# Stick-breaking attention: the sums over later key blocks are formed on GpSimd and shared by fewer, narrower matmuls

A Trainium2 kernel in raw Bass, reviewed for correctness before it was run.

## The reference

~~~python
import math
import jax, jax.numpy as jnp
from jax import lax
import numpy as np
D_MODEL = 1024
BATCH = 1
SEQ = 512
DEPTH = 1
EPS = 1e-6
A_GROUPS = 8
A_GROUP_DIM = D_MODEL // A_GROUPS
A_WIDTH = A_GROUPS * A_GROUP_DIM
CHUNK = 128
B_HEADS = 8
B_HEAD_DIM = D_MODEL // 16
B_V_DIM = 2 * B_HEAD_DIM
QK_WIDTH = B_HEADS * 2 * B_HEAD_DIM
B_WIDTH = B_HEADS * B_V_DIM
Q_BLOCK = 128
IN_COLS = 2 * A_WIDTH + 2 * QK_WIDTH + B_WIDTH
N_GROUPS = 4
EXPERTS_PER_GROUP = 8
N_EXPERTS = N_GROUPS * EXPERTS_PER_GROUP
TOP_K = 2
D_EXPERT = D_MODEL // 4
MOE_BLOCK = 128
def rmsnorm(x, g):
    xf = x.astype(jnp.float32)
    r = lax.rsqrt(jnp.mean(xf * xf, axis=-1, keepdims=True) + EPS)
    return (xf * r).astype(x.dtype) * g
def chunked_spatial_gating(u, v, g_v, w_s, b_s):
    bsz, s, _ = u.shape
    nc = s // CHUNK
    v = rmsnorm(v.reshape(bsz, s, A_GROUPS, A_GROUP_DIM), g_v)
    v = v.reshape(bsz, nc, CHUNK, A_GROUPS, A_GROUP_DIM)
    causal = jnp.tril(jnp.ones((CHUNK, CHUNK), dtype=bool))
    ws = jnp.where(causal[None], w_s, 0.0)
    z = jnp.einsum('gts,bcsgd->bctgd', ws, v) + b_s.T[None, None, :, :, None]
    return u * z.reshape(bsz, s, A_WIDTH)
def diff_attention(q, k, v, lam, slopes):
    bsz, nh, _, s, hd = q.shape
    nb = s // Q_BLOCK
    key_pos = jnp.arange(s)
    scale = hd ** -0.5
    def block(i):
        start = i * Q_BLOCK
        qb = lax.dynamic_slice_in_dim(q, start, Q_BLOCK, axis=3)
        sc = jnp.einsum('bhcqd,bhckd->bhcqk', qb, k,
                        preferred_element_type=jnp.float32) * scale
        q_pos = start + jnp.arange(Q_BLOCK)
        dist = (q_pos[:, None] - key_pos[None, :]).astype(jnp.float32)
        alibi = -slopes[:, None, None] * jnp.abs(dist)[None]
        sc = jnp.where((dist >= 0)[None, None, None], sc + alibi[None, :, None], -jnp.inf)
        p = jax.nn.softmax(sc, axis=-1)
        a = p[:, :, 0] - lam * p[:, :, 1]
        return jnp.einsum('bhqk,bhkd->bhqd', a.astype(v.dtype), v)
    out = lax.map(block, jnp.arange(nb))
    return out.transpose(1, 2, 0, 3, 4).reshape(bsz, nh, s, v.shape[-1])
def hierarchical_moe(h, w_rg, b_rg, w_re, b_re, w1, w3, w2):
    bsz, s, d = h.shape
    t = h.reshape(-1, d)
    n_tok = t.shape[0]
    g_prob = jax.nn.softmax((t @ w_rg + b_rg).astype(jnp.float32), axis=-1)
    g_gate, g_idx = lax.top_k(g_prob, 1)
    e_logits = (t @ w_re + b_re).astype(jnp.float32).reshape(n_tok, N_GROUPS, EXPERTS_PER_GROUP)
    e_logits = jnp.take_along_axis(e_logits, g_idx[:, :, None], axis=1)[:, 0]
    e_w, e_idx = lax.top_k(jax.nn.softmax(e_logits, axis=-1), TOP_K)
    e_w = e_w / jnp.sum(e_w, axis=-1, keepdims=True)
    weight = g_gate * e_w
    expert_id = g_idx * EXPERTS_PER_GROUP + e_idx
    combine = jnp.sum(jax.nn.one_hot(expert_id, N_EXPERTS, dtype=jnp.float32)
                      * weight[..., None], axis=1)
    def expert_block(args):
        tk, c = args
        hid = jax.nn.silu(jnp.einsum('td,edf->tef', tk, w1)) * jnp.einsum('td,edf->tef', tk, w3)
        hid = hid * c[:, :, None].astype(hid.dtype)
        return jnp.einsum('tef,efd->td', hid, w2)
    y = lax.map(expert_block, (t.reshape(-1, MOE_BLOCK, d),
                               combine.reshape(-1, MOE_BLOCK, N_EXPERTS)))
    return y.reshape(bsz, s, d)
def first_inputs(seed: int = 0) -> dict:
    key = jax.random.key(seed)
    ks = jax.random.split(key, 32)
    f32 = jnp.float32
    L, D = DEPTH, D_MODEL
    def nrm(k, shape, scale):
        return jax.random.normal(k, shape, f32) * scale
    def gain(k, shape):
        return 1.0 + 0.02 * jax.random.normal(k, shape, f32)
    return {
        "x": jax.random.normal(ks[0], (BATCH, SEQ, D), f32),
        "norm1_g": gain(ks[1], (L, D)),
        "w_in": nrm(ks[2], (L, D, IN_COLS), D ** -0.5),
        "v_norm_g": gain(ks[3], (L, A_GROUPS, A_GROUP_DIM)),
        "w_s": nrm(ks[4], (L, A_GROUPS, CHUNK, CHUNK), CHUNK ** -0.5),
        "b_s": 1.0 + 0.02 * jax.random.normal(ks[5], (L, A_GROUPS, CHUNK), f32),
        "q_norm_g": gain(ks[6], (L, B_HEAD_DIM)),
        "k_norm_g": gain(ks[7], (L, B_HEAD_DIM)),
        "lambda_q1": nrm(ks[8], (L, B_HEAD_DIM), 0.1),
        "lambda_k1": nrm(ks[9], (L, B_HEAD_DIM), 0.1),
        "lambda_q2": nrm(ks[10], (L, B_HEAD_DIM), 0.1),
        "lambda_k2": nrm(ks[11], (L, B_HEAD_DIM), 0.1),
        "sub_norm_g": gain(ks[12], (L, B_V_DIM)),
        "w_up_a": nrm(ks[13], (L, A_WIDTH, D), A_WIDTH ** -0.5),
        "w_up_b": nrm(ks[14], (L, B_WIDTH, D), B_WIDTH ** -0.5),
        "w_gate": nrm(ks[15], (L, D, 2 * D), D ** -0.5),
        "b_gate": nrm(ks[16], (L, 2 * D), 0.02),
        "w_out": nrm(ks[17], (L, D, D), D ** -0.5),
        "norm2_g": gain(ks[18], (L, D)),
        "w_rg": nrm(ks[19], (L, D, N_GROUPS), D ** -0.5),
        "b_rg": nrm(ks[20], (L, N_GROUPS), 0.01),
        "w_re": nrm(ks[21], (L, D, N_EXPERTS), D ** -0.5),
        "b_re": nrm(ks[22], (L, N_EXPERTS), 0.01),
        "w1": nrm(ks[23], (L, N_EXPERTS, D, D_EXPERT), D ** -0.5),
        "w3": nrm(ks[24], (L, N_EXPERTS, D, D_EXPERT), D ** -0.5),
        "w2": nrm(ks[25], (L, N_EXPERTS, D_EXPERT, D), D_EXPERT ** -0.5),
    }
def first_block(x, norm1_g, w_in, v_norm_g, w_s, b_s, q_norm_g, k_norm_g,
              lambda_q1, lambda_k1, lambda_q2, lambda_k2, sub_norm_g,
              w_up_a, w_up_b, w_gate, b_gate, w_out, norm2_g,
              w_rg, b_rg, w_re, b_re, w1, w3, w2):
    bsz, s, d = x.shape
    slopes = jnp.exp2(-8.0 * (jnp.arange(B_HEADS) + 1) / B_HEADS)
    splits = [A_WIDTH, 2 * A_WIDTH, 2 * A_WIDTH + QK_WIDTH, 2 * A_WIDTH + 2 * QK_WIDTH]
    for l in range(DEPTH):
        lam_init = 0.8 - 0.6 * math.exp(-0.3 * l)
        h = rmsnorm(x, norm1_g[l])
        proj = h @ w_in[l]
        u, v_a, q, k, v_b = jnp.split(proj, splits, axis=-1)
        y_a = chunked_spatial_gating(u, v_a, v_norm_g[l], w_s[l], b_s[l])
        q = rmsnorm(q.reshape(bsz, s, B_HEADS, 2, B_HEAD_DIM), q_norm_g[l]).transpose(0, 2, 3, 1, 4)
        k = rmsnorm(k.reshape(bsz, s, B_HEADS, 2, B_HEAD_DIM), k_norm_g[l]).transpose(0, 2, 3, 1, 4)
        vb = v_b.reshape(bsz, s, B_HEADS, B_V_DIM).transpose(0, 2, 1, 3)
        lam = (jnp.exp(jnp.sum(lambda_q1[l].astype(jnp.float32) * lambda_k1[l].astype(jnp.float32)))
               - jnp.exp(jnp.sum(lambda_q2[l].astype(jnp.float32) * lambda_k2[l].astype(jnp.float32)))
               + lam_init)
        o = diff_attention(q, k, vb, lam, slopes)
        o = rmsnorm(o, sub_norm_g[l]) * (1.0 - lam_init)
        y_b = o.transpose(0, 2, 1, 3).reshape(bsz, s, B_WIDTH)
        gates = jax.nn.sigmoid(h @ w_gate[l] + b_gate[l])
        g_a, g_b = jnp.split(gates, 2, axis=-1)
        merged = g_a * (y_a @ w_up_a[l]) + g_b * (y_b @ w_up_b[l])
        x = x + merged @ w_out[l]
        h2 = rmsnorm(x, norm2_g[l])
        x = x + hierarchical_moe(h2, w_rg[l], b_rg[l], w_re[l], b_re[l], w1[l], w3[l], w2[l])
    return x
CHUNK_2 = 64
SB_BLOCK = 128
DN_HEADS = 4
DN_DK = 128
DN_DV = 128
DN_CONV = 4
SB_HEADS = 8
SB_DH = 64
DN_WIDTH = DN_HEADS * DN_DV
SB_WIDTH = SB_HEADS * SB_DH
N_BRANCH = 2
A_QKV1 = 2 * DN_HEADS * DN_DK + DN_WIDTH
A_Z1 = A_QKV1 + DN_WIDTH
A_B1 = A_Z1 + DN_HEADS
A_A1 = A_B1 + DN_HEADS
B_QKV1 = A_A1 + 3 * SB_WIDTH
B_Z1 = B_QKV1 + SB_WIDTH
G1 = B_Z1 + N_BRANCH * D_MODEL
PROJ_WIDTH = G1
def _rms(x, gain):
    xf = x.astype(jnp.float32)
    return xf * lax.rsqrt(jnp.mean(xf * xf, axis=-1, keepdims=True) + EPS) * gain.astype(jnp.float32)
def _l2n(x):
    return x * lax.rsqrt(jnp.sum(x * x, axis=-1, keepdims=True) + EPS)
def _causal_dwconv(u, w):
    k_len, c = w.shape
    return lax.conv_general_dilated(u, w[:, None, :].astype(u.dtype), window_strides=(1,),
                                    padding=[(k_len - 1, 0)],
                                    dimension_numbers=('NWC', 'WIO', 'NWC'),
                                    feature_group_count=c)
def _gated_delta_rule(q, k, v, g, beta):
    b, s, h, dk = q.shape
    dv = v.shape[-1]
    n = s // CHUNK_2
    def blocks(t):
        return jnp.moveaxis(t.reshape(b, n, CHUNK_2, h, -1), 3, 1)
    q = blocks(q) * dk ** -0.5
    k = blocks(k)
    v = blocks(v)
    g = jnp.moveaxis(g.reshape(b, n, CHUNK_2, h), 3, 1)
    beta = jnp.moveaxis(beta.reshape(b, n, CHUNK_2, h), 3, 1)
    gc = jnp.cumsum(g, axis=-1)
    causal = jnp.tril(jnp.ones((CHUNK_2, CHUNK_2), dtype=bool))
    strict = jnp.tril(jnp.ones((CHUNK_2, CHUNK_2), dtype=bool), -1)
    decay = jnp.exp(jnp.where(causal, gc[..., :, None] - gc[..., None, :], -jnp.inf))
    kk = jnp.einsum('bhnid,bhnjd->bhnij', k, k)
    m = jnp.where(strict, beta[..., :, None] * kk * decay, 0.0)
    eye = jnp.eye(CHUNK_2, dtype=m.dtype)
    rhs = jnp.concatenate([beta[..., None] * v,
                           beta[..., None] * k * jnp.exp(gc)[..., None]], axis=-1)
    sol = lax.linalg.triangular_solve(eye + m, rhs, left_side=True, lower=True, unit_diagonal=True)
    u, w = sol[..., :dv], sol[..., dv:]
    qk = jnp.where(causal, jnp.einsum('bhnid,bhnjd->bhnij', q, k) * decay, 0.0)
    q_dec = q * jnp.exp(gc)[..., None]
    k_dec = k * jnp.exp(gc[..., -1:] - gc)[..., None]
    g_end = jnp.exp(gc[..., -1])
    def step(state, inp):
        qk_c, qd_c, kd_c, u_c, w_c, ge_c = inp
        v_new = u_c - jnp.einsum('bhck,bhkv->bhcv', w_c, state)
        o = (jnp.einsum('bhck,bhkv->bhcv', qd_c, state)
             + jnp.einsum('bhij,bhjv->bhiv', qk_c, v_new))
        state = state * ge_c[..., None, None] + jnp.einsum('bhck,bhcv->bhkv', kd_c, v_new)
        return state, o
    xs = tuple(jnp.moveaxis(t, 2, 0) for t in (qk, q_dec, k_dec, u, w, g_end))
    state0 = jnp.zeros((b, h, dk, dv), q.dtype)
    _, o = lax.scan(step, state0, xs)
    return jnp.transpose(o, (1, 0, 3, 2, 4)).reshape(b, s, h, dv)
def _stick_breaking(q, k, v):
    _, _, s, d = q.shape
    scale = d ** -0.5
    outs = []
    for blk in range(s // SB_BLOCK):
        q0 = blk * SB_BLOCK
        end = q0 + SB_BLOCK
        z = jnp.einsum('bhqd,bhkd->bhqk', q[:, :, q0:end], k[:, :, :end]) * scale
        qi = q0 + jnp.arange(SB_BLOCK)[:, None]
        kj = jnp.arange(end)[None, :]
        mask = kj < qi
        log_keep = jnp.where(mask, jax.nn.log_sigmoid(-z), 0.0)
        rest = lax.cumsum(log_keep, axis=3, reverse=True) - log_keep
        a = jnp.where(mask, jnp.exp(jax.nn.log_sigmoid(z) + rest), 0.0)
        outs.append(jnp.einsum('bhqk,bhkd->bhqd', a, v[:, :, :end]))
    return jnp.concatenate(outs, axis=2)
def _layer(x, norm_gain, w_in, b_gate, conv_w, a_log, dt_bias, dn_out_gain,
           sb_q_gain, sb_k_gain, w_up_a, w_up_b, w_out):
    f32 = jnp.float32
    b, s, _ = x.shape
    xn = _rms(x, norm_gain).astype(x.dtype)
    proj = jnp.einsum('bsd,dp->bsp', xn, w_in)
    nqk = DN_HEADS * DN_DK
    qkv_a = jax.nn.silu(_causal_dwconv(proj[..., :A_QKV1], conv_w)).astype(f32)
    q_a = _l2n(qkv_a[..., :nqk].reshape(b, s, DN_HEADS, DN_DK))
    k_a = _l2n(qkv_a[..., nqk:2 * nqk].reshape(b, s, DN_HEADS, DN_DK))
    v_a = qkv_a[..., 2 * nqk:].reshape(b, s, DN_HEADS, DN_DV)
    z_a = proj[..., A_QKV1:A_Z1].astype(f32)
    beta = jax.nn.sigmoid(proj[..., A_Z1:A_B1].astype(f32))
    g = -jnp.exp(a_log.astype(f32)) * jax.nn.softplus(proj[..., A_B1:A_A1].astype(f32)
                                                       + dt_bias.astype(f32))
    o_a = _gated_delta_rule(q_a, k_a, v_a, g, beta)
    o_a = _rms(o_a, dn_out_gain).reshape(b, s, DN_WIDTH) * jax.nn.silu(z_a)
    y_a = jnp.einsum('bsc,cd->bsd', o_a.astype(x.dtype), w_up_a)
    qkv_b = proj[..., A_A1:B_QKV1].astype(f32).reshape(b, s, 3, SB_HEADS, SB_DH)
    q_b = jnp.swapaxes(_rms(qkv_b[:, :, 0], sb_q_gain), 1, 2)
    k_b = jnp.swapaxes(_rms(qkv_b[:, :, 1], sb_k_gain), 1, 2)
    v_b = jnp.swapaxes(qkv_b[:, :, 2], 1, 2)
    z_b = proj[..., B_QKV1:B_Z1].astype(f32)
    o_b = jnp.swapaxes(_stick_breaking(q_b, k_b, v_b), 1, 2).reshape(b, s, SB_WIDTH)
    o_b = o_b * jax.nn.silu(z_b)
    y_b = jnp.einsum('bsc,cd->bsd', o_b.astype(x.dtype), w_up_b)
    gates = jax.nn.sigmoid(proj[..., B_Z1:G1].astype(f32) + b_gate.astype(f32))
    merged = gates[..., :D_MODEL] * y_a.astype(f32) + gates[..., D_MODEL:] * y_b.astype(f32)
    return x + jnp.einsum('bsd,de->bse', merged.astype(x.dtype), w_out)
def second_inputs(seed: int = 0) -> dict:
    key = jax.random.key(seed)
    ks = jax.random.split(key, 14)
    f32 = jnp.float32
    nl = DEPTH
    nrm = jax.random.normal
    x = nrm(ks[0], (BATCH, SEQ, D_MODEL), f32)
    norm_gain = 1.0 + 0.02 * nrm(ks[1], (nl, D_MODEL), f32)
    w_in = nrm(ks[2], (nl, D_MODEL, PROJ_WIDTH), f32) * D_MODEL ** -0.5
    b_gate = 0.02 * nrm(ks[3], (nl, N_BRANCH * D_MODEL), f32)
    conv_w = nrm(ks[4], (nl, DN_CONV, A_QKV1), f32) * DN_CONV ** -0.5
    a_log = jnp.log(jax.random.uniform(ks[5], (nl, DN_HEADS), f32, minval=1.0, maxval=16.0))
    dt = jnp.exp(jax.random.uniform(ks[6], (nl, DN_HEADS), f32,
                                    minval=math.log(1e-3), maxval=math.log(1e-1)))
    dt_bias = dt + jnp.log(-jnp.expm1(-dt))
    dn_out_gain = 1.0 + 0.02 * nrm(ks[7], (nl, DN_DV), f32)
    sb_q_gain = 1.0 + 0.02 * nrm(ks[8], (nl, SB_DH), f32)
    sb_k_gain = 1.0 + 0.02 * nrm(ks[9], (nl, SB_DH), f32)
    w_up_a = nrm(ks[10], (nl, DN_WIDTH, D_MODEL), f32) * DN_WIDTH ** -0.5
    w_up_b = nrm(ks[11], (nl, SB_WIDTH, D_MODEL), f32) * SB_WIDTH ** -0.5
    w_out = nrm(ks[12], (nl, D_MODEL, D_MODEL), f32) * D_MODEL ** -0.5
    return {'x': x, 'norm_gain': norm_gain, 'w_in': w_in, 'b_gate': b_gate, 'conv_w': conv_w,
            'a_log': a_log, 'dt_bias': dt_bias, 'dn_out_gain': dn_out_gain,
            'sb_q_gain': sb_q_gain, 'sb_k_gain': sb_k_gain, 'w_up_a': w_up_a,
            'w_up_b': w_up_b, 'w_out': w_out}
def second_block(x, norm_gain, w_in, b_gate, conv_w, a_log, dt_bias, dn_out_gain,
              sb_q_gain, sb_k_gain, w_up_a, w_up_b, w_out):
    h = x
    for layer in range(DEPTH):
        h = _layer(h, norm_gain[layer], w_in[layer], b_gate[layer], conv_w[layer],
                   a_log[layer], dt_bias[layer], dn_out_gain[layer], sb_q_gain[layer],
                   sb_k_gain[layer], w_up_a[layer], w_up_b[layer], w_out[layer])
    return h
def setup_inputs(seed=0):
    out = dict(first_inputs(seed))
    for name, value in second_inputs(seed + 1).items():
        if name != "x":
            out[name + "_2"] = value
    return out
def reference(
    x, norm1_g, w_in, v_norm_g, w_s, b_s, q_norm_g, k_norm_g, lambda_q1, lambda_k1, lambda_q2,
    lambda_k2, sub_norm_g, w_up_a, w_up_b, w_gate, b_gate, w_out, norm2_g, w_rg, b_rg, w_re,
    b_re, w1, w3, w2, norm_gain_2, w_in_2, b_gate_2, conv_w_2, a_log_2, dt_bias_2,
    dn_out_gain_2, sb_q_gain_2, sb_k_gain_2, w_up_a_2, w_up_b_2, w_out_2,
):
    x = first_block(
        x, norm1_g, w_in, v_norm_g, w_s, b_s, q_norm_g, k_norm_g, lambda_q1, lambda_k1,
        lambda_q2, lambda_k2, sub_norm_g, w_up_a, w_up_b, w_gate, b_gate, w_out, norm2_g, w_rg,
        b_rg, w_re, b_re, w1, w3, w2,
    )
    return second_block(
        x, norm_gain_2, w_in_2, b_gate_2, conv_w_2, a_log_2, dt_bias_2, dn_out_gain_2,
        sb_q_gain_2, sb_k_gain_2, w_up_a_2, w_up_b_2, w_out_2,
    )
_drawn_inputs = setup_inputs
def setup_inputs(seed=0):
    import zlib
    import numpy as np
    out = dict(_drawn_inputs(seed))
    spreads = {}
    factors = {'v_norm_g': 3.841,
     'b_s': 3.051,
     'q_norm_g': 4.395,
     'k_norm_g': 2.943,
     'lambda_k1': 5.281,
     'lambda_q2': 5.657,
     'sub_norm_g': 4.047,
     'b_gate': 3.865,
     'b_rg': 6.009,
     'b_re': 4.889,
     'norm_gain_2': 5.877,
     'b_gate_2': 8.0,
     'dn_out_gain_2': 8.0,
     'sb_q_gain_2': 8.0,
     'sb_k_gain_2': 8.0}
    for name, (base, spread) in spreads.items():
        noise = np.random.default_rng([zlib.crc32(name.encode()), seed]).standard_normal(out[name].shape)
        drawn = base * np.exp(spread * noise) if base else spread * noise
        out[name] = __import__('jax').numpy.asarray(drawn.astype(out[name].dtype))
    for name, factor in factors.items():
        out[name] = (out[name] * factor).astype(out[name].dtype)
    return out
~~~

## The kernel before

This version passed the check below.

Parts that the change does not touch are left out, as marked.

~~~python
import collections
from contextlib import ExitStack
import concourse.bass as bass
import concourse.mybir as mybir
F32 = mybir.dt.float32
F32R = mybir.dt.float32r
I32 = mybir.dt.int32
U32 = mybir.dt.uint32
BF16 = mybir.dt.bfloat16
ALU = mybir.AluOpType
ACT = mybir.ActivationFunctionType
AX_X = mybir.AxisListType.X
MUL, ADD, SUB, MAX, MIN = ALU.mult, ALU.add, ALU.subtract, ALU.max, ALU.min
P = 128
BANKS = 8
BANK = 512
EPS = 1e-6
NEG = -1.0e30
class Signal:
    def __init__(self, sem, step=1):
        self.sem, self.step, self.count, self.at, self.counting = sem, step, 0, {}, True
    def mark(self, *event):
# ... lines 23 to 66 left out
def build(nc, x, norm1_g, w_in, v_norm_g, w_s, b_s, q_norm_g, k_norm_g, lambda_q1, lambda_k1,
# ... lines 68 to 71 left out
    sem = lambda name: ctx.enter_context(nc.semaphore(name))
    sb = lambda name, shape, dt=F32: ctx.enter_context(nc.sbuf_tensor(name, shape, dt))
    SEQ, D = x.shape[1], x.shape[2]
    NT = SEQ // P
    KD = D // P
    HB = 4
    UNIT = 2048
    G_A, DG = v_norm_g.shape[1], v_norm_g.shape[2]
    HEADS1, HD = 8, q_norm_g.shape[1]
    DV1 = 2 * HD
    LAM_INIT = 0.8 - 0.6 * 1.0
    NG, NE = w_rg.shape[2], w_re.shape[2]
    EPG = NE // NG
    DE = w1.shape[3]
    TOPK = 2
    CAP = 64
    EXTRA = (SEQ * TOPK) // (CAP + 1)
    PAIRS = NE // 2
    COLS = PAIRS + EXTRA
    assert NE % (2 * NG) == 0 and 2 * CAP == P and COLS <= P
    DH, DK = a_log_2.shape[1], 128
    SBH, SBD = 8, sb_q_gain_2.shape[1]
    TAPS = conv_w_2.shape[1]
    LEAD = TAPS - 1
    LEVELS = 6
    NB = 2 * DH
    N16 = NT * DH
    NH = DH * DK
    xn_dram = nc.dram_tensor("xn_scratch", [SEQ, D], F32, kind="Internal").ap()
    gate_dram = nc.dram_tensor("gate_scratch", [KD, P, SEQ], F32, kind="Internal").ap()
    x2_dram = nc.dram_tensor("x2_scratch", [SEQ, D], F32, kind="Internal").ap()
    NR, NS = 3, 2
    raw = sb("raw", [P, NR, UNIT])
    with nc.sbuf_tensor("w_plain", [P, 2 * NS, UNIT], F32) as w_plain:
# ... lines 106 to 108 left out
    with nc.sbuf_tensor("h_plain", [P, 4, UNIT], F32) as h_plain:
# ... lines 110 to 112 left out
    with nc.sbuf_tensor("y_plain", [P, 2, KD, SEQ], F32) as y_plain:
# ... lines 114 to 117 left out
    W = sb("work", [P, 4, UNIT])
    T = sb("scratch", [P, 5632])
    C = sb("consts", [P, 1536])
    SM = sb("smalls", [P, 2360])
    SI = sb("small_ints", [P, 192], I32)
    SX = sb("extra_tiles", [P, NE], I32)
# ... lines 124 to 127 left out
    PS = ctx.enter_context(nc.psum_tensor("PS", [P, BANKS, BANK], F32))
# ... lines 129 to 223 left out
    units, unit = [], {}
    def matrix(name, src, rows_, c0):
        unit[name] = len(units), rows_ // BANK
        for r in range(rows_ // BANK):
# ... lines 228 to 243 left out
    B_A = 4 * NH
    QKV_B = B_A + NB
    Z_B = QKV_B + 3 * SBH * SBD
# ... lines 247 to 263 left out
    MOE = len(units)
# ... lines 265 to 269 left out
    TWO = len(units)
# ... lines 271 to 274 left out
    LATE = len(units)
# ... lines 276 to 287 left out
    UNITS = len(units)
    y_slots = [y_plain[:, n // 2, HB * (n % 2):HB * (n % 2) + HB, :].rearrange("p k n -> p (k n)") for n in range(4)]
    slots = [raw[:, n, :] for n in range(NR)]
    slots += [w_plain[:, n, :] for n in range(2 * NS)] + [h_plain[:, n, :] for n in range(4)] + y_slots
    slots += [m_all[:, n * UNIT:(n + 1) * UNIT] for n in range(2)]
    slots += [T[:, BANK + n * UNIT:BANK + (n + 1) * UNIT] for n in range(2)]
    W_SLOT, H_SLOT = NR, NR + 2 * NS
    Y_SLOT = H_SLOT + 4
    M_SLOT, T_SLOT = Y_SLOT + 4, Y_SLOT + 6
# ... lines 297 to 313 left out
    def split_place(j):
        s = split_slot[j]
        return whi[:, s, :], wlo[:, s, :]
    pe, ve, ac, po = (Signal(sem(f"{n}_done")) for n in ("tensor", "vector", "scalar", "pool"))
    landing = lambda name: Signal(sem(f"{name}_landed"), 16)
    x_got = [landing(f"x_tile{i}") for i in range(NT)]
    vec_got, row_got, ba_got, ws_got, wr_got, xw_got, g2_got, xn_put, x1_put, x2_got, out_put = (
# ... lines 321 to 328 left out
    ov_xg, ov_w, ov_y = (landing(f"over_{n}") for n in ("tokens", "weights", "rows"))
    signals = [pe, ve, ac, po, *x_got, vec_got, row_got, ba_got, ws_got, wr_got, xw_got, g2_got, xn_put, x1_put,
               x2_got, out_put, *raw_got, *gate_put, *gate_got, *xg_got, yo_put, *x2_tile, ov_pe, ov_ve, ov_ac, ov_xg, ov_w, ov_y]
    bank = Banks()
    def inside(*key):
        return PS[:, bank.of[key] if not pe.counting else 0, :]
    def emptied(key):
        done = ("out", *(key or ()))
# ... lines 337 to 344 left out
    DEEP = 3
    S_ = T[:, 512:512 + DEEP * 1024].rearrange("p (u c n) -> p u c n", u=DEEP, c=2)
    SQ = T[:, 512:512 + UNIT]
    AT = T[:, 3584:3584 + 1024].rearrange("p (u n) -> p u n", u=2)
# ... lines 349 to 353 left out
    STEPS = len(steps)
    AHEAD = 2
    SPLITS = (18, 34, 50, 66)
    GATED = 2 * KD * HB
# ... lines 358 to 368 left out
    XG = W[:, 0, :].rearrange("p (u d) -> p u d", u=2)
    YO = W[:, 1, :].rearrange("p (u d) -> p u d", u=2)
    TOK = W[:, 2, :].rearrange("p (u k n) -> p u k n", u=2, k=KD)
    SG = W[:, 3, 0:2 * DE].rearrange("p (u n) -> p u n", u=2)
    HID = W[:, 3, 512:512 + 2 * DE].rearrange("p (u n) -> p u n", u=2)
    HT = W[:, 3, 1024:1024 + 4 * P].rearrange("p (u k n) -> p u k n", u=2, k=2)
# ... lines 375 to 381 left out
    OVT, OVU, OVD = PS[:, 0:2, :], PS[:, 2, :], PS[:, 4:6, :]
    NAT = tiles(W[:, 0:3, :].rearrange("p a n -> p (a n)"))
    UB = T[:, 1024:1024 + 2 * (SEQ + 4)].rearrange("p (u n) -> p u n", u=2)
    SGB = T[:, 2560:2560 + 2 * SEQ].rearrange("p (u n) -> p u n", u=2)
    CV = W[:, 3, :].rearrange("p (c n) -> p c n", c=HB)
    bat = T[0:NB, 3584:3584 + SEQ]
    ZA = m_all[:, 0:UNIT].rearrange("p (c n) -> p c n", c=HB)
    ZB = m_all[:, UNIT:2 * UNIT].rearrange("p (c n) -> p c n", c=HB)
    places = [T[:, n * BANK:(n + 1) * BANK] for n in range(11)]
    places += [W[:, 3, n * BANK:(n + 1) * BANK] for n in range(4)]
    places += [y_plain[:, a, n, :] for a in range(2) for n in range(KD)]
    places = [heads(a) for a in places]
    S, vn = places.pop(0), places.pop(0)
    sets = [places[12:24], places[0:12]]
    kd_of = [sets[0][4], places[25], places[26], sets[1][4]]
    qT_of = [sets[0][2], sets[1][2], places[27], places[28]]
    beside_sq = places[24].rearrange("p h n -> p (h n)")
    beside_nat = {"qb": raw[:, 1, :], "kb": raw[:, 2, :]}
    PAUSE = 5
    spread = lambda a, i: bc(by_tile(a, i), [P, DH, DK])
    each = lambda a: a.unsqueeze(1).broadcast_to([P, DH, P])
    O = NAT[:, :, 2 * NH:3 * NH]
    sq_out = T[:, 0:UNIT]
    tmp2 = T[:, UNIT:UNIT + 2 * BANK].rearrange("p (u n) -> p u n", u=2)
    SQ2 = T[:, 0:UNIT]
    qS = W[:, 1, :].rearrange("p (c n) -> p c n", c=HB)
    kS = W[:, 2, :].rearrange("p (c n) -> p c n", c=HB)
    vS = tiles(W[:, 0, :])
    tri, nones = level[0], level[1]
    widths = [SEQ - P * j for j in range(NT)]
    offs = {3: 0, 2: P, 1: 3 * P, 0: 6 * P}
    rounds = [((3, 2), 0, 3 * P), ((1,), 3 * P, 3 * P), ((0,), 6 * P, 4 * P)]
    sticks = [(pair, *r) for pair in range(SBH // 2) for r in rounds]
    STICKS, RING, STEEP = len(sticks), 3, 17.0
    SP_ = T[:, 0:4 * 10 * P].rearrange("p (b u n) -> p b u n", b=2, u=2)
    shares = [W[:, 3, 8 * P:14 * P], m_all[:, 0:6 * P], m_all[:, 6 * P:12 * P], W[:, 3, 0:8 * P]]
    shares = [a.rearrange("p (u n) -> p u n", u=2) for a in shares]
    shares_of = lambda s: shares[s // 3 % 2 if s % 3 == 0 else 1 + s % 3]
    OUT_ = T[:, 40 * P:40 * P + BANK]
    stick_banks = lambda s: PS[:, 2 * (s % RING):2 * (s % RING) + 2, :]
    out_bank = lambda pair: 2 * RING + pair % 2
    before = dict.fromkeys(range(BANKS))
    TEMPORARIES = t_at[0]
    def tensor(e):
        on = Waits(e)
        def fresh(*key):
            bank.take(key)
            on.wait_ge(*emptied(bank.before[key]))
            return PS[:, bank.of[key], :]
        def turn(o, i):
            n = i.shape[0]
            return e.transpose(o, i, ident[0:n, 0:n])
        def passes(o, lh, ll, rh, rl, start, stop):
            e.matmul(o, lh, rh, start=start, stop=False)
            e.matmul(o, lh, rl, start=False, stop=False)
            return e.matmul(o, ll, rh, start=False, stop=stop)
        def normalise_by_tile(tag):
            on.wait_ge(*po["ident"])
            for k in range(KD):
                bank.take((tag, k))
            for i in range(NT):
                on.wait_ge(*(ve[tag, "xs", i] if i < NT - 1 else ac[tag, "xs", i]))
                for k in range(KD):
                    if i == 0:
                        on.wait_ge(*emptied(bank.before[tag, k]))
                    m = turn(PS[:, bank.of[tag, k], i * P:i * P + P], xs[:, i, k * P:k * P + P])
                    if i == NT - 1:
                        m.then_inc(*pe.mark(tag, k))
                        bank.filled((tag, k))
        def turn_tile(i):
            on.wait_ge(*ve["out", "wo", 1, i])
            for a in range(2):
                ps = fresh("x1t", i, a)
                for k in range(HB):
                    m = turn(ps[:, k * P:k * P + P], x1[:, i, (a * HB + k) * P:(a * HB + k + 1) * P])
                m.then_inc(*pe.mark("x1t", i, a))
                bank.filled(("x1t", i, a))
        def router(i):
            of = slice(i * (NG + NE), (i + 1) * (NG + NE))
            on.wait_ge(*ve["router gains"])
            on.wait_ge(*ac["out", "x1t", i, 0])
            on.wait_ge(*ve["out", "x1t", i, 1])
            for k in range(KD):
                m = e.matmul(PS[:, bank.of["logits",], of], x1t[i][:, k, :], wr[:, k, :], start=k == 0, stop=k == KD - 1)
            if i == NT - 1:
                m.then_inc(*pe.mark("logits"))
# ... lines 468 to 470 left out
        def part(name, b, kh, turned, hi, lo, ready=None, by_k=None):
# ... lines 472 to 474 left out
            for c in range(HB):
                cols, key = slice(c * P, c * P + P), (name, b, c)
                if kh == 0:
                    bank.take(key)
                ps = PS[:, bank.of[key], :]
                for k in range(HB):
                    kk = kh * HB + k
# ... lines 482 to 494 left out
                    if k == HB - 1 and last:
                        m.then_inc(*pe.mark(*key))
                        bank.filled(key)
                        if c == HB - 1:
                            pe.also("unit", j)
                    elif k == HB - 1 and c == HB - 1:
                        m.then_inc(*pe.mark("unit", j))
                    yield
# ... lines 503 to 506 left out
        def natural_in_steps(name, b, ready):
            j0, n = unit[name, b]
            parts = [tuple(halves(j0 + kh)) for kh in range(n)]
            kt = n * HB
            for c0 in range(0, HB, 2):
                for c in (c0, c0 + 1):
                    bank.take((name, b, c))
                for kh in range(n):
                    for c in (c0, c0 + 1):
                        cols, key = slice(c * P, c * P + P), (name, b, c)
                        wh, wl = parts[kh]
                        for k in range(HB):
# ... lines 519 to 521 left out
                            if kk == 0:
                                on.wait_ge(*emptied(bank.before[key]))
                            m = passes(PS[:, bank.of[key], :], hthi[:, kk, cols], htlo[:, kk, cols], wh[:, k, :],
                                       wl[:, k, :], kk == 0, kk == kt - 1)
                            if kk == kt - 1:
# ... lines 527 to 532 left out
        on.wait_ge(*vec_got["all"])
        on.wait_ge(*po["ident"])
        ps = fresh("vectors")
        e.transpose(ps[:, 0:P], vrows[:, :], ident).then_inc(*pe.mark("vectors"))
# ... lines 537 to 539 left out
        for b in range(2):
            product("va", b, False, hthi, htlo, by_k=lambda k: ve["out", "n1", k])
            if b == 0:
                on.wait_ge(*po["spatial"])
                for half in range(2):
                    ps = fresh("wst", half)
# ... lines 546 to 549 left out
                    ps = fresh("bsb", half)
                    on.wait_ge(*po["ones"])
                    e.matmul(ps, ones[0:1, :], bsrow[:, half * BANK:half * BANK + BANK], start=True,
                             stop=True).then_inc(*pe.mark("bsb", half))
# ... lines 554 to 593 left out
        def times_v(b, n):
            h, i = steps[n]
            if i == 0:
                fresh("o", b, h)
            ps = PS[:, bank.of["o", b, h], :]
            on.wait_ge(*ac["out", "weights", b, n])
            on.wait_ge(*ac["out", "v", b, HB - 1])
# ... lines 601 to 682 left out
        on.wait_ge(*ve["both"])
        on.wait_ge(*po["upper"])
        e.matmul(rp, upper, both5, start=True, stop=False, skip_group_check=True)
        for j in range(NT):
# ... lines 687 to 835 left out
        for c in range(2):
# ... lines 837 to 839 left out
            if c == 0:
                m.then_inc(*pe.mark())
        m.then_inc(*pe.mark("sums"))
        bank.filled(("sums",))
        for _ in part("zb", 0, 0, True, hthi, htlo, h_ready):
# ... lines 845 to 870 left out
        def delta_tile(i):
            kT_, kbT, _, qdT, _, dec, MT, TI, TT, qkT, nwT, GR = sets[i % 2]
            qT_, kd = qT_of[i], kd_of[i]
            BT, Q = kT_, kbT
# ... lines 875 to 903 left out
            for c in range(2):
                R = slice(64 * c, 64 * c + 64)
# ... lines 906 to 921 left out
                for h in range(DH):
                    e.matmul(ps[:, h, :], qdT[:, h, :], S[:, h, :], start=True, stop=False)
                    m = e.matmul(ps[:, h, :], qkT[R, h, :], vn[R, h, :], start=False, stop=True)
                m.then_inc(*pe.mark(("qS", c), i))
                bank.filled((("qS", c), i))
# ... lines 927 to 966 left out
        def product_around(name, b, hi, lo, ready, early):
# ... lines 968 to 970 left out
            for kh in range(2):
                j = j0 + kh
                wh, wl = halves(j)
                for c in range(HB):
# ... lines 975 to 979 left out
                    for k in range(HB):
                        kk, cols = kh * HB + k, slice(c * P, c * P + P)
                        m = passes(PS[:, bank.of[key], :], hi[:, kk, cols], lo[:, kk, cols], wh[:, k, :],
                                   wl[:, k, :], kk == 0, kk == KD - 1)
                    if kh:
                        m.then_inc(*pe.mark(*key))
                        bank.filled(key)
                    elif c == HB - 1:
                        m.then_inc(*pe.mark("unit", j))
                if kh == 0:
                    early()
            pe.also("unit", j)
        product_around("vb", 0, hthi, htlo, h_ready, delta_output)
        for name in ("qb", "kb"):
            turn_block(name, 0, beside_nat[name], ve[name, 0, "normed"])
        for n in range(BANKS):
            bank.take(("claimed", n))
            before[bank.of["claimed", n]] = bank.before["claimed", n]
        def stick_scores(s):
            pair, blocks, at, w = sticks[s]
            z = stick_banks(s)
            if len(blocks) > 1:
                on.wait_ge(*ve["cleared", pair])
            elif s < RING:
                for u in range(2):
                    on.wait_ge(*emptied(before[2 * s + u]))
            else:
                on.wait_ge(*ac["out", "stick", s - RING])
            on.wait_ge(*ac["out", "turned", "qb", 0, HB - 1])
            on.wait_ge(*ac["out", "turned", "kb", 0, HB - 1])
            for j in blocks:
                o = offs[j] - at
                for u in range(2):
                    R = slice(64 * u, 64 * u + 64)
                    m = e.matmul(z[:, u, o:o + widths[j]], kS[R, pair, j * P:j * P + P], qS[R, pair, j * P:SEQ],
                                 start=len(blocks) == 1, stop=False, skip_group_check=True)
            on.wait_ge(*ve["tri"])
            for j in blocks:
                o = offs[j] - at
                for u in range(2):
                    m = e.matmul(z[:, u, o:o + P], mask[:, 0, :], mask[:, 1, :], start=False, stop=True, skip_group_check=True)
            m.then_inc(*pe.mark("stick", s))
        def stick_rest(s):
            pair, blocks, at, w = sticks[s]
            z = stick_banks(s)
            on.wait_ge(*ve["keep", s])
            for j in blocks:
                o = offs[j] - at
                for j2 in range(j, NT):
                    for u in range(2):
                        m = e.matmul(z[:, u, o + (j2 - j) * P:o + widths[j]], tri if j2 == j else nones,
                                     SP_[:, pair % 2, u, offs[j2]:offs[j2] + widths[j2]], start=False, stop=j2 == NT - 1,
                                     skip_group_check=True)
            m.then_inc(*pe.mark("rest", s))
        def stick_values(pair):
            b = out_bank(pair)
            on.wait_ge(*(emptied(before[b]) if pair < 2 else ve["out", "stick out", pair - 2]))
            on.wait_ge(*ac["out", "vb", 0, HB - 1])
            for s in (3 * pair + 2, 3 * pair + 1, 3 * pair):
                _, blocks, at, w = sticks[s]
                on.wait_ge(*ac["out", "stick", s])
                for j in reversed(blocks):
                    o = offs[j] - at
                    for u in range(2):
                        h, rows_ = 2 * pair + u, slice(SBD * u, SBD * u + SBD)
                        m = e.matmul(PS[rows_, b, j * P:SEQ], vS[:, j, h * SBD:(h + 1) * SBD],
                                     shares_of(s)[:, u, o:o + widths[j]], start=j == 0, stop=j == NT - 1,
                                     skip_group_check=True)
            m.then_inc(*pe.mark("stick values", pair))
        stick_scores(0)
        stick_scores(1)
        for s in range(STICKS):
            stick_rest(s)
            if s + 2 < STICKS:
                stick_scores(s + 2)
            if s and s % 3 == 0:
                stick_values(s // 3 - 1)
        stick_values(SBH // 2 - 1)
        for s in range(STICKS - RING, STICKS):
            for u in range(2):
                bank.inside[2 * (s % RING) + u] = "stick", s
                bank.full.append(2 * (s % RING) + u)
        for pair in (SBH // 2 - 2, SBH // 2 - 1):
            bank.inside[out_bank(pair)] = "stick out", pair
            bank.full.append(out_bank(pair))
        for b in range(2):
            product("g2a", b, True, hthi, htlo, h_ready)
        for b in range(2):
            product("u2a", b, True, yhi[:, 0:4, :], ylo[:, 0:4, :], by_k=lambda k: ve["ya2", k])
        for b in range(2):
            product("g2b", b, True, hthi, htlo, h_ready)
        for b in range(2):
            product("u2b", b, True, yhi[:, 4:8, :], ylo[:, 4:8, :], by_k=lambda k: ve["yb2", k])
        for b in range(2):
            product("out", b, False, hthi, htlo, by_k=lambda k: ve["merged2", k])
    def vector(e):
        on = Waits(e)
# ... lines 1077 to 1079 left out
        def settle():
            on.wait_ge(*ve.now())
        def red(o, a, op, neg=False):
            return e.tensor_reduce(o, a, AX_X, op, negate=neg)
        def split():
# ... lines 1085 to 1104 left out
        def normalise(tag, gains, before=()):
            s = tiles(m_all[:, :])
            on.wait_ge(*ac["squares", tag])
            r = inverse_rms(tag, NT, D)
# ... lines 1109 to 1167 left out
        for n, (a, c) in enumerate((("lq1", "lk1"), ("lq2", "lk2"))):
# ... lines 1169 to 1171 left out
            red(lam1[0:1, n:n + 1], lt, ADD).then_inc(*ve.mark())
        ve.also("lam sums")
        on.wait_ge(*ac["lam"])
        tt(lam3[0:1, :], lam2[0:1, 1:2], lam2[0:1, 0:1], SUB).then_inc(*ve.mark())
        settle()
        ts(lam3[0:1, :], lam3[0:1, :], -LAM_INIT, None, ADD).then_inc(*ve.mark("lam"))
        def gains_and_distances():
# ... lines 1179 to 1181 left out
            for n, a in (("q1", gq8["q1"]), ("q2", gq8["q2"])):
                ts(a, columns[n], HD ** -0.5, None, MUL).then_inc(*ve.mark("gains"))
            on.wait_ge(*po["iota"])
            on.wait_ge(*pe["z", G_A - 1])
            e.tensor_copy(dist, dist_i).then_inc(*ve.mark("dist"))
        def scores(b, n):
            h, i = steps[n]
            u, w = n % DEEP, P * (i + 1)
            if i == 0:
                on.wait_ge(*po["dist"])
                on.wait_ge(*pe["turned", "k", b, HB - 1])
                settle()
# ... lines 1194 to 1344 left out
        eidx = count_up[:, 0:NE]
        on.wait_ge(*po["count"])
        e.tensor_copy(count_up, iot_i).then_inc(*ve.mark())
        def first_of(values, best, n):
# ... lines 1349 to 1393 left out
        E = [picks[:, n * NT:(n + 1) * NT, :] for n in range(2)]
# ... lines 1395 to 1449 left out
        e.tensor_copy(place_f, place_i).then_inc(*ve.mark())
        on.wait_ge(*po["tokens"])
        e.tensor_copy(tok_f, toki).then_inc(*ve.mark())
        is_col = tmp_(2 * NT, COLS)
# ... lines 1454 to 1459 left out
        for n in range(2):
            of = slice(n * NT, (n + 1) * NT)
            tt(val[:, 0, of, :], is_col[:, of], bc(tok_f, [P, NT, COLS]), MUL).then_inc(*ve.mark("val"))
        tt(val[:, 1], is_col, bc(wt.rearrange("p a b -> p (a b)"), [P, 2 * NT, COLS]), MUL).then_inc(
            *ve.mark("val weights"))
# ... lines 1465 to 1538 left out
        normalise("n3", g3)
        on.wait_ge(*po["distance"])
        ii, jj = T[:, 0:P].bitcast(I32), T[:, P:2 * P].bitcast(I32)
        xr, sh = T[:, 2 * P:3 * P].bitcast(I32), T[:, 3 * P:4 * P].bitcast(I32)
# ... lines 1543 to 1613 left out
        ve.also("lengths")
        on.wait_ge(*pe["sums"])
        e.tensor_copy(sums, inside("sums")[:, 0:4 * N16]).then_inc(*ve.mark("out", "sums"))
        settle()
        tt(edl, sums[:, N16:2 * N16], gc, SUB).then_inc(*ve.mark("edl"))
        silu_gate("za", ZA)
        split()
# ... lines 1621 to 1641 left out
        def delta_tile(i):
# ... lines 1643 to 1682 left out
            for c in range(2):
                R = slice(64 * c, 64 * c + 64)
# ... lines 1685 to 1713 left out
        def beside_steps():
            for name in ("qb", "kb"):
                for c in range(HB):
# ... lines 1717 to 1721 left out
                    red(stat[name][0][:, c * SBH:(c + 1) * SBH], beside_sq.rearrange("p (g d) -> p g d", d=SBD),
                        ADD).then_inc(*ve.mark("sums", name, c))
                settle()
                mean_square(name, 32, SBD)
# ... lines 1726 to 1774 left out
        settle()
        tt(tri, upper, ones, SUB).then_inc(*ve.mark())
        settle()
        ts(mask[:, 1, :], tri, -NEG, None, MUL).then_inc(*ve.mark())
        e.tensor_copy(mask[:, 0, :], ident).then_inc(*ve.mark())
        ts(nones, ones, -1.0, None, MUL).then_inc(*ve.mark("tri"))
        def stick_held(s):
            pair, blocks, at, w = sticks[s]
            on.wait_ge(*pe["stick", s])
            if pair > 1:
                on.wait_ge(*pe["rest", 3 * pair - 4])
            ts(SP_[:, pair % 2, :, at:at + w], stick_banks(s)[:, :, 0:w], STEEP, None, MIN).then_inc(
                *ve.mark("held", s))
        def stick_softplus(s):
            pair, blocks, at, w = sticks[s]
            sp = SP_[:, pair % 2, :, at:at + w]
            on.wait_ge(*ac["log part", s])
            tt(sp, stick_banks(s)[:, :, 0:w], sp, MAX).then_inc(*ve.mark("keep", s))
        def stick_out(pair):
            on.wait_ge(*pe["stick values", pair])
# ... lines 1795 to 1851 left out
    def scalar(e):
# ... lines 1853 to 1856 left out
        LOGS = "natural_log_exp_and_others"
# ... lines 1858 to 1918 left out
        for b in range(2):
# ... lines 1920 to 1931 left out
            for g in range(4):
                gg = b * 4 + g
                on.wait_ge(*ve["gated", gg])
                act(yhi[:, gg, :], spat_tmp[:, g % 2, :], ACT.Copy).then_inc(*ac.mark("ya hi", gg))
        on.wait_ge(*ve["lam sums"])
        act(lam2[0:1, :], lam1[0:1, :], ACT.Exp).then_inc(*ac.mark("lam"))
        def gates(name, bias, c0, ready):
            for b in range(2):
                split()
                split()
                for c in range(HB):
                    k = b * HB + c
                    on.wait_ge(*pe[name, b, c])
                    for r in ready:
                        on.wait_ge(*r)
                    act(gate[:, k, :], inside(name, b, c), ACT.Sigmoid, bias=bias[:, c0 + k:c0 + k + 1]).then_inc(
                        *ac.mark("out", name, b, c))
        def turn_block(tag, b, dst, gain, free):
# ... lines 1950 to 2210 left out
        act(edl, edl, ACT.Exp).then_inc(*ac.mark())
        act(gend, sums[:, 2 * N16:], ACT.Exp).then_inc(*ac.mark())
        act(egc, gc, ACT.Exp).then_inc(*ac.mark("decays"))
        silu_gate("za", lambda c: ve["silu", 10 + c])
# ... lines 2215 to 2233 left out
        def delta_tile(i):
            kT_, kbT, _, qdT, _, dec, MT, TI, TT, qkT, nwT, GR = sets[i % 2]
            Q = kbT
# ... lines 2237 to 2252 left out
            for c in range(2):
                R = slice(64 * c, 64 * c + 64)
# ... lines 2255 to 2271 left out
        def beside_steps():
            before = None
            for name in ("qb", "kb"):
                dst = tiles(beside_nat[name])
                for c in range(HB):
# ... lines 2277 to 2283 left out
                    else:
                        on.wait_ge(*ve["lo", LATE - 2])
                        on.wait_ge(*ve["tiles clear"])
                    before = "sums", name, c
                    act(beside_sq, inside(name, 0, c), ACT.Square).then_inc(*ac.mark("squares", name, c))
                    act(dst[:, c, :], inside(name, 0, c), ACT.Copy).then_inc(*ac.mark("out", name, 0, c))
# ... lines 2290 to 2300 left out
        for i in range(2):
            weighted(i)
        free = lambda c: ve["out", "za", 0, HB - 2 + c]
        silu_gate("zb", free, range(HB - 1))
        for i in range(2):
# ... lines 2306 to 2326 left out
        def stick_log(s):
            pair, blocks, at, w = sticks[s]
            sp = SP_[:, pair % 2, :, at:at + w]
            on.wait_ge(*ve["held", s])
            act(sp, sp, ACT.Exp).then_inc(*ac.mark())
            settle()
            act(sp, sp, ACT.Ln, bias=1.0).then_inc(*ac.mark("log part", s))
        def stick_shares(s):
            pair, blocks, at, w = sticks[s]
            on.wait_ge(*pe["rest", s])
            if s // 3 >= (2 if s % 3 == 0 else 1):
                on.wait_ge(*pe["stick values", s // 3 - (2 if s % 3 == 0 else 1)])
# ... lines 2339 to 2343 left out
        stick_log(1)
        for s in range(STICKS):
            stick_shares(s)
            if s > 3 and s % 3 == 1:
                stick_high(s // 3 - 1)
            if s + 2 < STICKS:
                stick_log(s + 2)
            if s == 0:
# ... lines 2352 to 2362 left out
    def gpsimd(e):
        on = Waits(e)
        def settle():
            on.wait_ge(*po.now())
        e.memset(ident, 0.0).then_inc(*po.mark())
        settle()
        e.affine_select(out=ident, in_=ident, compare_op=ALU.not_equal, fill=1.0, base=0, pattern=[[-1, P]],
                        channel_multiplier=1).then_inc(*po.mark("ident"))
        settle()
        e.memset(ones, 1.0).then_inc(*po.mark("ones"))
        settle()
        e.affine_select(out=upper, in_=ones, compare_op=ALU.is_gt, fill=0.0, base=0, pattern=[[1, P]],
                        channel_multiplier=-1).then_inc(*po.mark("upper"))
        on.wait_ge(*ws_got["all"])
        e.affine_select(out=wsn, in_=wsn, compare_op=ALU.is_ge, fill=0.0, base=0, pattern=[[0, G_A], [-1, P]],
                        channel_multiplier=1).then_inc(*po.mark("spatial"))
        on.wait_ge(*ve["ya", G_A - 1])
        on.wait_ge(*pe["z", G_A - 1])
        on.wait_ge(*ve["out", "nlam"])
        e.iota(dist_i, pattern=[[1, BANK]], base=-(SEQ - P), channel_multiplier=-1).then_inc(*po.mark("iota"))
        on.wait_ge(*ve["dist"])
        e.affine_select(out=dist, in_=dist, compare_op=ALU.is_ge, fill=NEG, base=SEQ - P, pattern=[[-1, BANK]],
                        channel_multiplier=1).then_inc(*po.mark("dist"))
        e.iota(iot_i, pattern=[[1, P]], base=0, channel_multiplier=0).then_inc(*po.mark("count"))
        e.iota(toki, pattern=[[P, NT]], base=1, channel_multiplier=1).then_inc(*po.mark("tokens"))
        for k in range(KD):
            on.wait_ge(*ac["out", "gb", k // HB, k % HB])
# ... lines 2390 to 2394 left out
        def gather(m):
# ... lines 2396 to 2399 left out
            e.indirect_dma_start(out=XG[:, m % 2, :], out_offset=None, in_=xn_dram,
                                 in_offset=bass.IndirectOffsetOnAxis(ap=idx[:, m:m + 1], axis=0),
                                 bounds_check=SEQ - 1, oob_is_err=False).then_inc(*xg_got[m % 2].mark(m))
        def add_rows(m):
            on.wait_ge(*ac["out", "down", m, 0])
            on.wait_ge(*ve["out", "down", m, 1])
            on.wait_ge(*x1_put["all"])
            if m:
                on.wait_ge(*yo_put[m - 1])
            e.indirect_dma_start(out=x2_dram, out_offset=bass.IndirectOffsetOnAxis(ap=idx[:, m:m + 1], axis=0),
                                 in_=YO[:, m % 2, :], in_offset=None, bounds_check=SEQ - 1, oob_is_err=False,
                                 compute_op=ADD).then_inc(*yo_put.mark(m))
        for m in range(2):
            gather(m)
        for m in range(PAIRS):
            if m + 2 < PAIRS:
                gather(m + 2)
            add_rows(m)
        v = e.value_load(ov_ids[0:1, EXTRA:EXTRA + 1], min_val=0, max_val=EXTRA)
        with e.If(v):
            more = Waits(e)
            more.wait_ge(*ve["experts"])
            more.wait_ge(*ac["experts"])
            more.wait_ge(*yo_put[PAIRS - 1])
            for j in range(EXTRA):
                if j:
                    more.wait_ge(*ov_y[j - 1])
                of = idx[:, PAIRS + j:PAIRS + j + 1]
                e.indirect_dma_start(out=oxg, out_offset=None, in_=xn_dram,
                                     in_offset=bass.IndirectOffsetOnAxis(ap=of, axis=0), bounds_check=SEQ - 1,
                                     oob_is_err=False).then_inc(*ov_xg.mark(j))
                more.wait_ge(*ov_ve["down", j, 1])
                e.indirect_dma_start(out=x2_dram, out_offset=bass.IndirectOffsetOnAxis(ap=of, axis=0), in_=oxg,
                                     in_offset=None, bounds_check=SEQ - 1, oob_is_err=False,
                                     compute_op=ADD).then_inc(*ov_y.mark(j))
            more.wait_ge(*ov_y[EXTRA - 1])
        on.wait_ge(*ve["out", "n3", KD - 1])
        ii, jj = T[:, 0:P].bitcast(I32), T[:, P:2 * P].bitcast(I32)
        e.iota(ii, pattern=[[1, P]], base=0, channel_multiplier=0).then_inc(*po.mark())
        e.iota(jj, pattern=[[0, P]], base=0, channel_multiplier=1).then_inc(*po.mark("distance"))
    def sync(e):
        on = Waits(e)
        def load(j):
            s, prior = raw_slot[j], raw_prior[j]
            if prior is None:
                if Y_SLOT <= s < M_SLOT:
                    on.wait_ge(*pe["ub", 1, HB - 1])
                    if s == Y_SLOT + 3:
                        on.wait_ge(*ve["gain", NT - 1])
                elif W_SLOT <= s < Y_SLOT:
                    on.wait_ge(*pe["wo", 1, HB - 1])
                elif M_SLOT <= s < T_SLOT:
                    on.wait_ge(*x1_put["all"])
                    on.wait_ge(*ve["gain", NT - 1])
                elif s >= T_SLOT:
                    on.wait_ge(*ve["overflow"])
                    on.wait_ge(*pe["info weights"])
            elif MOE <= prior < TWO:
                on.wait_ge(*pe["unit", prior])
            elif prior < LATE <= j and s:
                on.wait_ge(*pe["turned", "kb" if s == 2 else "qb", 0, HB - 1])
            else:
                on.wait_ge(*ve["lo", prior])
            for place, src in units[j]:
                e.dma_start(place(raw_place(j)), src).then_inc(*raw_got[raw_slot[j]].mark(j))
        for i in range(NT):
            e.dma_start(m_all[:, i * D:(i + 1) * D], xv[:, i, :]).then_inc(*x_got[i].mark(i))
        on.wait_ge(*ve["rows"])
        for place, src in column_loads[EARLY:]:
            e.dma_start(place, src).then_inc(*vec_got.mark())
        vec_got.also("all")
        for j in range(NR):
            load(j)
        e.dma_start(wba, W_IN2[:, B_A:B_A + NB].rearrange("(k p) n -> p k n", p=P)).then_inc(*ba_got.mark("all"))
        for place, src in row_loads:
            e.dma_start(place, src).then_inc(*row_got.mark())
        row_got.also("all")
        for j in range(NR, NR + NS):
            load(j)
        e.dma_start(wsn, w_s[0].rearrange("g t s -> t g s")).then_inc(*ws_got.mark())
# ... lines 2480 to 2534 left out
    for s in signals:
        s.count, s.counting = 0, False
    bank.begin()
    with nc.Block() as block:
# ... lines 2539 to 2554 left out
INPUTS = ("x", "norm1_g", "w_in", "v_norm_g", "w_s", "b_s", "q_norm_g", "k_norm_g", "lambda_q1",
# ... lines 2556 to 2559 left out
def kernel(**inputs):
    import numpy as np
    from concourse import bacc
    from concourse.bass_utils import run_bass_kernel_spmd
    nc = bacc.Bacc("TRN2", target_bir_lowering=False, num_devices=1)
    arrays, args = {}, []
    for name in INPUTS:
        a = np.ascontiguousarray(inputs[name])
        arrays[f"in_{name}"] = a
        args.append(nc.dram_tensor(f"in_{name}", a.shape, mybir.dt.from_np(a.dtype),
                                   kind="ExternalInput").ap())
    shape = inputs["x"].shape
    args.append(nc.dram_tensor("result", shape, F32, kind="ExternalOutput").ap())
# ... lines 2573 to 2576 left out
~~~

## The change

The remaining-stick term of each key block needs the softplus of every later key block summed per query. The old code added each later block with its own matmul against `nones`. The new code lets the otherwise idle GpSimd add those blocks elementwise into `later_1` and `later_0`, so the tensor engine applies `nones` once per query range. Per head of a pair the moving columns fall from 20 to 16 blocks of 128.

~~~diff
--- before.py
+++ after.py
@@ -417,8 +417,10 @@
     shares = [W[:, 3, 8 * P:14 * P], m_all[:, 0:6 * P], m_all[:, 6 * P:12 * P], W[:, 3, 0:8 * P]]
     shares = [a.rearrange("p (u n) -> p u n", u=2) for a in shares]
     shares_of = lambda s: shares[s // 3 % 2 if s % 3 == 0 else 1 + s % 3]
     OUT_ = T[:, 40 * P:40 * P + BANK]
+    later_1 = W[:, 3, 14 * P:16 * P].rearrange("p (u n) -> p u n", u=2)
+    later_0 = m_all[:, 12 * P:16 * P].rearrange("p (u n) -> p u n", u=2)
     stick_banks = lambda s: PS[:, 2 * (s % RING):2 * (s % RING) + 2, :]
     out_bank = lambda pair: 2 * RING + pair % 2
     before = dict.fromkeys(range(BANKS))
     TEMPORARIES = t_at[0]
@@ -1022,14 +1024,21 @@
         def stick_rest(s):
             pair, blocks, at, w = sticks[s]
             z = stick_banks(s)
             on.wait_ge(*ve["keep", s])
+            sp = lambda j, c0, c1: lambda u: SP_[:, pair % 2, u, offs[j] + c0 * P:offs[j] + c1 * P]
+            sums = {3: [], 2: [(1, 2, sp(3, 0, 1))], 1: [(1, 2, sp(2, 0, 1)), (2, 3, lambda u: later_1[:, u, :])],
+                    0: [(1, 2, sp(1, 0, 1)), (2, 4, lambda u: later_0[:, u, :])]}
+            if s % 3:
+                on.wait_ge(*po["later", s])
             for j in blocks:
                 o = offs[j] - at
-                for j2 in range(j, NT):
+                for u in range(2):
+                    m = e.matmul(z[:, u, o:o + widths[j]], tri, sp(j, 0, NT - j)(u), start=False, stop=j == NT - 1,
+                                 skip_group_check=True)
+                for c0, c1, of in sums[j]:
                     for u in range(2):
-                        m = e.matmul(z[:, u, o + (j2 - j) * P:o + widths[j]], tri if j2 == j else nones,
-                                     SP_[:, pair % 2, u, offs[j2]:offs[j2] + widths[j2]], start=False, stop=j2 == NT - 1,
+                        m = e.matmul(z[:, u, o + c0 * P:o + c1 * P], nones, of(u), start=False, stop=c1 == NT - j,
                                      skip_group_check=True)
             m.then_inc(*pe.mark("rest", s))
         def stick_values(pair):
             b = out_bank(pair)
@@ -2436,8 +2445,23 @@
         on.wait_ge(*ve["out", "n3", KD - 1])
         ii, jj = T[:, 0:P].bitcast(I32), T[:, P:2 * P].bitcast(I32)
         e.iota(ii, pattern=[[1, P]], base=0, channel_multiplier=0).then_inc(*po.mark())
         e.iota(jj, pattern=[[0, P]], base=0, channel_multiplier=1).then_inc(*po.mark("distance"))
+        for s in range(STICKS):
+            pair = s // 3
+            sp = lambda j, c0, c1: SP_[:, pair % 2, :, offs[j] + c0 * P:offs[j] + c1 * P]
+            if s % 3 == 0:
+                on.wait_ge(*ve["keep", s])
+                if s:
+                    on.wait_ge(*pe["rest", s - 2])
+                e.tensor_tensor(later_1, sp(2, 1, 2), sp(3, 0, 1), ADD).then_inc(*po.mark("later", s + 1))
+            elif s % 3 == 1:
+                on.wait_ge(*ve["keep", s])
+                if s > 1:
+                    on.wait_ge(*pe["rest", s - 2])
+                settle()
+                e.tensor_tensor(later_0[:, :, 0:P], sp(1, 1, 2), sp(2, 0, 1), ADD).then_inc(*po.mark())
+                e.tensor_tensor(later_0[:, :, P:2 * P], sp(1, 2, 3), later_1, ADD).then_inc(*po.mark("later", s + 1))
     def sync(e):
         on = Waits(e)
         def load(j):
             s, prior = raw_slot[j], raw_prior[j]
~~~

## The check

The check is the build for the chip, then a run in the instruction-level simulator with its race detector on. The run must end, and the outputs must be finite and agree with the reference within bounds. The ways it can end:

A. it passes
B. a data race: two accesses to the same memory (SBUF, PSUM or DRAM) that nothing orders, a PSUM bank conflict among them
C. a semaphore race: a wait that different increments can meet, or an increment or clear that is not ordered with a wait and can change what the wait sees
D. deadlock or hang: instructions wait on each other for ever, whether the build finds the cycle, the simulator stops, or the run times out
E. NaN or inf turns up in an output or on the way
F. wrong values: finite, but they differ from the reference by more than the check allows
G. a read of memory that was never written or still holds another tile's data, or an access out of bounds
H. the build refuses the kernel: no space, an operand or instruction that the hardware rules do not allow, or a check of the builder such as low-precision accumulation
I. the chip stops the program with an error

## The review, before the run

**Algebra.** Block `j` holds queries `j..3`, with offsets 3:0, 2:P, 1:3P and 0:6P.
- Block 2: query 3 needs block 3, which is `sp(3, 0, 1)`.
- Block 1: query 2 needs `sp(2, 0, 1)`. Query 3 needs `sp(2, 1, 2) + sp(3, 0, 1)`, which is `later_1`.
- Block 0: query 1 needs `sp(1, 0, 1)`. Query 2 needs `sp(1, 1, 2) + sp(2, 0, 1)`. Query 3 needs `sp(1, 2, 3) + later_1`.

All match the old loop over `j2`. Widths agree: `later_1[:, u, :]` is 128 columns and `later_0[:, u, :]` is 256, against `c1 - c0` of 1 and 2. `tri` still covers all of `widths[j]`. The `stop` flag falls on the last matmul of each block, and every start is False, as before.

**RAW into the tensor engine.** Marks `("later", s + 1)` are made at `s % 3` of 0 and 1, giving 1, 2, 4, 5, 7, 8, 10, 11. The waits `po["later", s]` under `if s % 3` ask for exactly these. The first `later_0` add marks before the second, so the second's count covers both.

**WAR against the tensor engine.** `later_1` is read in rests 1, 4, 7, 10. Its rewrites at s = 3, 6, 9 wait for rests 1, 4, 7. `later_0` is read in rests 2, 5, 8, 11. Its rewrites at 4, 7, 10 wait for rests 2, 5, 8.

**SP_ has a new reader.** Besides `pe["stick", s]`, `stick_held` for pair p > 1 waits `pe["rest", 3 * pair - 4]`. For pair 2 that is rest 2, which waited for `later 2`, the last GpSimd read of pair 0. The reuse is ordered transitively.

**GpSimd against itself.** `settle()` precedes the read of `later_1`, so that RAW is closed. The rewrite of `later_1` at s = 3 follows the s = 1 add that read it. `keep 3` and `rest 1` do not imply `later 2`, so only program order on one engine separates them. It is a write after a read on the same partitions, hence the same Q7 core. The Trainium skill's GPSIMD Engine Reference warns of reading partitions another core wrote, which is not this case. A detector that wanted a semaphore even here would object.

**Borrowed memory.** `later_1` is `W[:, 3, 14P:16P]`, past `shares[0]`, which ends at 14P. It was the upper half of `sets[0][0]` (`kT_`/`BT`) in the delta tiles. The first write waits `ve["keep", 0]`, which follows `log part 0`, `held 0` and `pe["stick", 0]`. Those come after the delta work on all three engines.

`later_0` is `m_all[:, 12P:16P]`, the fourth chunk of `ZA`. `shares[2]` already overwrites chunks 1 and 2 after rest 1, so the gating by `ZA` should be over by `keep 1`. The vector lines that read chunk 3 are not shown. At the far end, anything reloading that tile of `m_all` already had to wait for the last `stick_values`, which follows rest 11 on the tensor engine.

**Deadlock.** GpSimd at s waits `keep s` and rest s − 2. Scores s are issued before rest s − 1, so `keep s` never needs `later s + 1`. Rest s + 1 needs `later s + 1`, which needs only `keep s` and older rests. There is no cycle. The loop is the last GpSimd work, so no earlier `po` count moves.

**Operands and numerics.** All operands are fp32 in SBUF from partition 0, and GpSimd touches no PSUM. Masked entries reach `SP_` as 0 through the MAX with the log part, so the sums stay finite. One extra fp32 rounding is harmless. The local `sums` hides the outer name only inside `stick_rest`.

**Least trust.** The reuse of `later_1` by GpSimd at `s % 3 == 0` deserves the least, then the unseen last use of `ZA` chunk 3.

A 0.75, B 0.15, C 0.01, D 0.02, E 0.01, F 0.02, G 0.02, H 0.02, I 0.00
Forecast: A

## The result

The version failed with a data race.

~~~text
RaceCondition: Single-core race (core 0)
WRITE(work) without proper synchronization with prior op READ(work) which is Pool instruction #63, but this WRITE is only synchronized with Pool instructions through #61.
Prior Instruction I-11511 :  PL TensorTensor out=[dt.float32@merged_set+1664:[[4096, 128], [256, 2], [1, 128]]] in=[dt.float32@scratch_set+640:[[5632, 128], [1280, 2], [1, 128]], dt.float32@work_set+7936:[[8192, 128], [1, 256]]] op=AluOpType.add  update:S[pool_done]++1
Current Instruction I-11514 :  PL TensorTensor wait:S[tensor_done]>=600 out=[dt.float32@work_set+7936:[[8192, 128], [1, 256]]] in=[dt.float32@scratch_set+2816:[[5632, 128], [1280, 2], [1, 128]], dt.float32@scratch_set+2560:[[5632, 128], [1280, 2], [1, 128]]] op=AluOpType.add  update:S[pool_done]++1
~~~

## The repair

A later version passed the same check. Against the failing version:

~~~diff
--- before.py
+++ after.py
@@ -2447,18 +2447,19 @@
         e.iota(ii, pattern=[[1, P]], base=0, channel_multiplier=0).then_inc(*po.mark())
         e.iota(jj, pattern=[[0, P]], base=0, channel_multiplier=1).then_inc(*po.mark("distance"))
         for s in range(STICKS):
             pair = s // 3
             sp = lambda j, c0, c1: SP_[:, pair % 2, :, offs[j] + c0 * P:offs[j] + c1 * P]
             if s % 3 == 0:
                 on.wait_ge(*ve["keep", s])
                 if s:
                     on.wait_ge(*pe["rest", s - 2])
+                settle()
                 e.tensor_tensor(later_1, sp(2, 1, 2), sp(3, 0, 1), ADD).then_inc(*po.mark("later", s + 1))
             elif s % 3 == 1:
                 on.wait_ge(*ve["keep", s])
                 if s > 1:
                     on.wait_ge(*pe["rest", s - 2])
                 settle()
                 e.tensor_tensor(later_0[:, :, 0:P], sp(1, 1, 2), sp(2, 0, 1), ADD).then_inc(*po.mark())
                 e.tensor_tensor(later_0[:, :, P:2 * P], sp(1, 2, 3), later_1, ADD).then_inc(*po.mark("later", s + 1))
     def sync(e):
~~~

## Why

The fault is a write after a read on GpSimd itself, on the buffer `later_1`, with no wait between the two instructions that covers the read.

The message can be decoded from the layouts. `later_1` is `W[:, 3, 14 * P:16 * P]`, which starts at element 3·2048 + 14·128 = 7936, the `work_set+7936` in both instructions.

- **Prior instruction.** It writes `merged_set+1664`, which is 12P + P, the second half of `later_0`. It reads `scratch_set+640`, which is `offs[1] + 2P` = 5P for an even pair. It is therefore the add `e.tensor_tensor(later_0[:, :, P:2 * P], sp(1, 2, 3), later_1, ADD)`.
- **Current instruction.** It reads `scratch_set+2816` and `scratch_set+2560`. One half of `SP_` is 2·10·128 = 2560 elements, so these are `sp(2, 1, 2)` and `sp(3, 0, 1)` of an odd pair. It is the add that rewrites `later_1` at `s % 3 == 0`.

The operands fit s = 3 (after the read at s = 1) and s = 9 (after s = 7). Trip s = 3 comes first and has the same gap.

Each pair makes three Pool adds: one into `later_1` at `s % 3 == 0`, then two into `later_0`. If the reader is #63, the first half of `later_0` is #62, the preceding write of `later_1` is #61, and the rewrite is #64.

Every wait that could cover #63 stops at #61:

- `settle()` at s = 1 runs before #62 and #63, so it covers Pool marks up to #61.
- `on.wait_ge(*pe["rest", s - 2])` at s = 3 asks for rest 1. Rest 1 itself waited for `po["later", 1]`, which is #61.
- `on.wait_ge(*ve["keep", s])` asks for keep 3, which follows scores 3. The tensor engine issues scores 3 after rest 1 and before rest 2, so this also reaches only #61.

Rest 2 is the first event that waits for `po["later", 2]`, which is #63, and nothing at s = 3 asks for rest 2. Hence the text "only synchronized with Pool instructions through #61".

The repair is one line, `settle()` in the `s % 3 == 0` branch. It waits for every Pool mark made so far, so the second `later_0` add must have completed before `later_1` is written again. It adds a real ordering edge, and the later version passed the same check. At s = 0 it only waits for earlier Pool work, which has no bearing on this fault.

The existing `settle()` at `s % 3 == 1` is unrelated to the failure: it covers the read of the freshly written `later_1`. The matmul changes, the `sums` table, the `po["later", s]` waits and the placement of the two buffers were not altered by the repair.

Asking for `pe["rest", s - 1]` when s > 0 would also carry the edge, because rest 2 waits for #63. That is not run.

## On a chip

Probably only the checker objects: both adds cover the same 128 partitions, and the Trainium skill's GPSIMD Engine Reference says each Q7 core begins the next instruction when it has finished its own share of the last, and names as the hazard a core reading partitions that another core wrote. The page does not treat a write after a read on one core, and no chip run is shown. If the write did overtake the read, the second half of `later_0` would hold a wrong sum and the attention output would be wrong.

## The review in hindsight

The review named the cause and chose another letter. It wrote "`keep 3` and `rest 1` do not imply `later 2`, so only program order on one engine separates them", which is the tool's finding, and it even noted that "A detector that wanted a semaphore even here would object."

The step that went wrong is resting the forecast on "It is a write after a read on the same partitions, hence the same Q7 core." The statement holds, but it argues about the chip, while the check includes a race detector. The review gave a data race 0.15 and did not look in the code for signs of whether the detector accepts program order on one engine.

The review was right that `settle()` closes the read of `later_1` at `s % 3 == 1`. It did not ask why that branch has a wait for earlier Pool work and the other has none.

The code gave a sign before any run. `gpsimd` puts `settle()` between `e.memset(ident, 0.0)` and the `affine_select` on `ident`, which touch the same partitions on the same engine, though that pair is a read after a write. In the new loop one branch has `settle()` and the other, which rewrites the buffer just read, does not.

The waits for `rest s - 2` were checked correctly for the tensor engine's reads. GpSimd is a second reader of `later_1`, and its last read belongs to `later s - 1`, one step further on.

## What to carry to other kernels

When a scratch buffer is rewritten on each trip, list every reader, the writing engine included, and find a wait that reaches each one's last read. With hand-placed semaphores, program order on GpSimd did not satisfy this race detector even for a write after a read at the same addresses. Compare the count that each wait carries transitively with the number of the last reader: here the waits reached #61 and the reader was #63.
